# A change to a kernel

A Trainium2 kernel in raw Bass. Each change is traced through the code before it is run; then its result is given, and at the end why.

## The inputs

From the reference program:

~~~python
D_MODEL = 1024
BATCH = 1
SEQ = 512
DEPTH = 1
CHUNK = 64
N_META = 16
Q_BLOCK = 128
HEAD_DIM = 64
N_HEADS_FOX = 8
N_HEADS_SB = 8
WIDTH_FOX = N_HEADS_FOX * HEAD_DIM
WIDTH_SB = N_HEADS_SB * HEAD_DIM
D_FF = 2816
CONV_WIDTH = 3
EPS = 1e-6
SPLIT_SIZES = (WIDTH_FOX, WIDTH_FOX, WIDTH_FOX, N_HEADS_FOX,
               WIDTH_SB, WIDTH_SB, WIDTH_SB, D_MODEL, D_MODEL)
PROJ_WIDTH = sum(SPLIT_SIZES)
SPLIT_POINTS = tuple(sum(SPLIT_SIZES[:i + 1]) for i in range(len(SPLIT_SIZES) - 1))
PLE_DIM = 256
GLA_HEADS = 4
GLA_DK = 128
GLA_DV = 256
GLA_LOWRANK = 16
GLA_TAU = 16.0
GLA_CHUNK = 64
DSA_HEADS = 8
DSA_LATENT = 128
IDX_HEADS = 8
IDX_DIM = 64
TOPK_MAX = 256
REL_BUCKETS = 32
REL_MAX_DIST = 128
IN_SIZES = (
    GLA_HEADS * GLA_DK,
    GLA_HEADS * GLA_DK,
    GLA_HEADS * GLA_DV,
    GLA_HEADS * GLA_DV,
    GLA_LOWRANK,
    DSA_HEADS * DSA_LATENT,
    DSA_LATENT,
    IDX_HEADS * IDX_DIM,
    IDX_DIM,
    IDX_HEADS,
    2 * D_MODEL,
)
def setup_inputs(seed=0):
    out = dict(first_inputs(seed))
    for name, value in second_inputs(seed + 1).items():
        if name != "x":
            out[name + "_2"] = value
    return out
def setup_inputs(seed=0):
    import zlib
    import numpy as np
    out = dict(_drawn_inputs(seed))
    spreads = {}
    factors = {'conv_b': 3.174,
     'ffn1_norm_2': 4.269,
     'mix_norm_2': 2.676,
     'gla_alpha_b_2': 7.122,
     'gla_out_norm_2': 6.235,
     'ckv_norm_2': 8.0,
     'ffn2_norm_2': 5.075,
     'ple_norm_2': 8.0}
    for name, (base, spread) in spreads.items():
        noise = np.random.default_rng([zlib.crc32(name.encode()), seed]).standard_normal(out[name].shape)
        drawn = base * np.exp(spread * noise) if base else spread * noise
        out[name] = __import__('jax').numpy.asarray(drawn.astype(out[name].dtype))
    for name, factor in factors.items():
        out[name] = (out[name] * factor).astype(out[name].dtype)
    return out
~~~

## The kernel

This version passes the check below. Parts that the changes do not touch are left out, as marked.

~~~python
import math
from contextlib import ExitStack
import numpy as np
import concourse.bass as bass
from concourse import mybir
F32 = mybir.dt.float32
F32R = mybir.dt.float32r
I32 = mybir.dt.int32
ALU = mybir.AluOpType
ACT = mybir.ActivationFunctionType
AX = mybir.AxisListType
P = 128
D = 1024
KC = D // P
META = 16
SEQ = 512
T1 = SEQ + META
HALF = T1 // 2
BANK = 512
FF = 2816
FC = FF // P
# ... lines 22 to 30 left out
U_WOUT = U_O + 4
U_UP = U_WOUT + 4
U_DOWN = U_UP + FC
U_END1 = U_DOWN + FC // 2
U_F1I = U_END1
U_F1O = U_F1I + FC
U_GQK = U_F1O + FC // 2
U_GV = U_GQK + 4
U_SPC = U_GV + 4
U_GR = U_SPC + 2
U_MG1 = U_GR + 4
U_GLAO = U_MG1 + 4
U_IQ = U_GLAO + 4
U_DQ = U_IQ + 2
U_MG2 = U_DQ + 4
U_DSAO = U_MG2 + 4
U_MIXO = U_DSAO + 4
U_F2I = U_MIXO + 4
U_F2O = U_F2I + FC
U_PLEG = U_F2O + FC // 2
U_PLEP = U_PLEG + 4
U_END = U_PLEP + 1
(G_PRE, G_MIX, G_FFN, G_POST, G_F1, G_MIX2, G_GLA, G_F2, G_PLE, G_FIN) = range(0, 80, 8)
# ... lines 54 to 58 left out
C_N = C_BF + 1
class Count:
    def __init__(self, eng, sem):
        self.eng, self.sem, self.n, self.turn = eng, sem, 0, 0
# ... lines 63 to 66 left out
    def wait(self, value=None):
        self.eng.wait_ge(self.sem, self.turn + (self.n if value is None else value))
    def enter(self, turns_done, per_turn):
        self.first, self.per = self.n, per_turn
        self.turn = turns_done * per_turn
    def leave(self, turns):
        assert self.n == self.first + self.per
        self.n, self.turn = self.first + self.per * turns, 0
# ... lines 75 to 94 left out
def layout(v):
    w = v["w_in"][0]
    units = std_units(w, run_of(0, 8)) + row_units(w, 1024)
# ... lines 98 to 126 left out
             v["ffn2_norm_2"][0], v["ple_norm_2"][0], v["final_norm_2"]]
    cvec = np.concatenate([columns(a) for a in gains] + [columns(v["ckv_norm_2"][0]), columns(v["gla_alpha_b_2"][0])]
                          + [columns(v["conv_w"][0][t]) for t in range(3)] + [columns(v["conv_b"][0]), bf], axis=1)
# ... lines 130 to 136 stand in the diff
    with ExitStack() as ctx:
        signals = {}
        def sig(name):
            if name not in signals:
                signals[name] = ctx.enter_context(nc.semaphore(name))
            return signals[name]
        place = {"at": 16512}
        def at(name, shape, dt=F32, offset=None):
            size = int(np.prod(shape[1:])) * 4
            if offset is None:
                offset = place["at"]
                place["at"] += (size + 31) // 32 * 32
            return nc.alloc_sbuf_tensor_at(name, list(shape), dt, offset=offset)
# ... lines 150 to 153 left out
        x_at = place["at"]
        xhi = at("xhi", [P, KC, T1], F32R)
        xlo = at("xlo", [P, KC, T1], F32R)
        arena = place["at"]
        place["at"] += 2 * FC * SEQ * 4
        ident = at("ident", [P, P])
        masks_at = place["at"]
        masks = at("masks", [P, 3 * P + META])
        cv = at("cv", [P, C_N])
# ... lines 163 to 166 left out
        temp = place["at"]
# ... lines 168 to 173 left out
        one_col = small[:, 0:1]
# ... lines 175 to 181 left out
        def bank(i, n=1):
            return ps[:, i * BANK:(i + n) * BANK]
# ... lines 184 to 214 left out
        sb_l = [at(f"sb_l{i}", [P, BANK], offset=att + 2048 * i) for i in range(2)]
        sb_p = [at(f"sb_p{i}", [P, BANK], offset=att + 4096 + 2048 * i) for i in range(2)]
        sb_a = [at(f"sb_a{i}", [P, BANK], offset=att + 8192 + 2048 * i) for i in range(2)]
# ... lines 218 to 224 stand in the diff
        root = [at(f"root{i}", [P, T1], offset=temp + 4 * T1 * (5 + i)) for i in range(3)]
        hhi = at("hhi", [P, FC, SEQ], F32R, offset=arena)
        hlo = at("hlo", [P, FC, SEQ], F32R, offset=arena + 4 * FC * SEQ)
# ... lines 228 to 233 stand in the diff
        gqk = at("gqk", [P, 8, SEQ], offset=arena)
        gvt = at("gvt", [P, 4, D], offset=arena + 16384)
# ... lines 236 to 270 left out
        dl = [at(f"dl{i}", [P, SEQ], offset=temp + 2048 * i) for i in range(3)]
        dpt = [at(f"dpt{i}", [P, SEQ], offset=temp + 6144 + 2048 * i) for i in range(2)]
        dst_ = at("dst", [P, 3, 32], offset=temp + 10240)
# ... lines 274 to 280 stand in the diff
        iwt = per[:, 0:32]
        m8 = per[:, 32:40]
# ... lines 283 to 287 left out
        DI = [(j, hd) for j in range(4) for hd in range(8)]
        ND = len(DI)
# ... lines 290 to 357 left out
        def pair(ap):
            return ap.rearrange("p (c n) -> p c n", c=2)
        def norm_places(n):
            T, at_ = NORMS[n]
            if T == T1:
# ... lines 363 to 373 stand in the diff
            sp.dma_start(cv[:], cvec).then_inc(sig("gains_in"), 16)
            for q in range(4):
# ... lines 376 to 416 left out
        def _(act):
            step = Count(act, sig("act_step"))
            norms, roots = [1], [1]
            def weights_hi(b, pair, first=False):
                act.wait_ge(sig(f"raw_ready{b}"), pair * 16 + 16 * b)
                if not first:
                    act.wait_ge(sig("unit_done"), pair * 2 + (b - 1))
                nc.scalar.copy(whi[b][:], raw[b][:]).then_inc(sig("hi_done"), 1)
            def hi_of(u):
                if u < n_units:
                    weights_hi(u % 2, u // 2, u < 2)
            def rsqrt_of(total, share):
                n = roots[0]
                roots[0] += 1
                y = root[n % 2][:, 0:total.shape[-1]]
                nc.scalar.activation(y, total, ACT.Ln, bias=eps_col, scale=share).then_inc(sig("log_done"), 1)
                act.wait_ge(sig("log_done"), n + 1)
                nc.scalar.activation(y, y, ACT.Exp, scale=-0.5).then_inc(sig("root_done"), 1)
# ... lines 435 to 441 stand in the diff
                    dst = sq[k % 2]
                    if n in BY_PE:
                        if k >= 2:
                            act.wait_ge(sig("sq_used"), 7 * BY_PE.index(n) + k - 1)
                    elif k == 0:
                        dst = sq_sum
                    elif k >= 3:
                        act.wait_ge(sig("sq_added"), 7 * BY_ADDING.index(n) + k - 2)
                    nc.scalar.activation(dst[:, 0:T], view(k), ACT.Square).then_inc(sig("sq_done"), 1)
                if late is not None:
                    hi_of(late)
# ... lines 453 to 464 stand in the diff
            act.dma_start(fw0[:], fw).then_inc(sig("fw_in"), 16)
            act.dma_start(ident[:], ident_c).then_inc(sig("ident_in"), 16)
# ... lines 467 to 595 left out
            for m in range(8):
# ... lines 597 to 600 left out
                for c in (m, 8 + m):
                    nc.scalar.activation(gates[:, c, :], gates[:, c, :], ACT.Sigmoid).then_inc(sig("gate_on"), 1)
                act.wait_ge(sig("y_sum"), m + 1)
                nc.scalar.copy(yhi[:, m, :], yt[2 * (m % 2)][:]).then_inc(sig("y_hi"), 1)
            for u in range(U_WOUT, U_UP - 1):
# ... lines 606 to 612 stand in the diff
                act.wait_ge(sig("gate_ready"), i + (done + 1))
                if not first:
                    act.wait_ge(sig("prod"), i + done)
                return func(i)
            def conv_gate(i):
                nc.scalar.activation(gact[:], cg[:], ACT.Gelu_apprx_tanh).then_inc(sig("gate_act"), 1)
            def hidden_hi(i, unit0, done):
                b = (unit0 + 1) % 2
                weights_hi(b, i + ((unit0 + 1 - b) // 2 + 1))
                act.wait_ge(sig("prod"), i + (done + 1))
                nc.scalar.copy(hhi[:, bass.ds(i * 2, 2), :], cvl[:]).then_inc(sig("hid_hi"), 1)
            hidden_act(0, True, U_UP, 0, conv_gate)
            hidden_hi(0, U_UP, 0)
            with act.Fori(1, FC // 2) as i:
                hidden_act(i, False, U_UP, 0, conv_gate)
# ... lines 628 to 655 stand in the diff
            act.dma_start(relb[:], rel_bias).then_inc(sig("aux_in"), 16)
# ... lines 657 to 663 stand in the diff
                    act.wait_ge(sig("evac2"), u - U_GQK)
            def side_out(u0, c, dst, src, func, scale=1.0):
                if c % 2 == 0:
                    act.wait_ge(sig("side_half"), (0 if u0 == U_GR else 4) + c // 2 + 1)
                    nc.scalar.activation(dst, src, func, scale=scale).then_inc(sig("side_out"), 1)
# ... lines 669 to 772 left out
            for n in range(ND + 3):
# ... lines 774 to 784 left out
                                         accum_out=dst_[:, 1, n:n + 1]).then_inc(sig("da_exp"), 1)
                m = n - 3
# ... lines 787 to 816 stand in the diff
                if k >= 3:
                    act.wait_ge(sig("sq_added"), 7 * BY_ADDING.index(8) + k - 2)
                nc.scalar.activation(sq[k % 2][:, 0:SEQ] if k else sq_sum[:, 0:SEQ], hview(k), ACT.Square
                                     ).then_inc(sig("sq_done"), 1)
# ... lines 821 to 830 left out
        def _(dve):
            step = Count(dve, sig("dve_step"))
            norms, roots = [1], [1]
            vec = nc.vector
            def add_square(n, k):
                T, _ = NORMS[n]
                dve.wait_ge(sig("sq_done"), 8 * n + k + 1)
                if k >= 2:
                    dve.wait_ge(sig("sq_added"), 7 * BY_ADDING.index(n) + k - 1)
                vec.tensor_tensor(sq_sum[:, 0:T], sq_sum[:, 0:T], sq[k % 2][:, 0:T], ALU.add
                                  ).then_inc(sig("sq_added"), 1)
            def refined(total, share, done=None):
# ... lines 843 to 853 left out
                if done is not None:
                    ins.then_inc(sig(done), 1)
                    dve.wait_ge(sig(done), 1)
# ... lines 857 to 859 left out
                return y
            def norm():
# ... lines 862 to 868 stand in the diff
                        if k >= 3:
                            dve.wait_ge(sig("x_ready"), base + k - 2)
                        vec.scalar_tensor_tensor(out=nt[k % 3][:, 0:T], in0=view(k),
                                                 scalar=cv[:, gain + k:gain + k + 1], in1=scale,
# ... lines 873 to 882 stand in the diff
                        if k >= 3:
                            dve.wait_ge(sig("res_ready"), base + k - 2)
                        step.up(vec.scalar_tensor_tensor(out=nt[k % 3][:, 0:T], in0=mix[:, k, 0:T],
                                                         scalar=cv[:, gain + k:gain + k + 1], in1=scale,
                                                         op0=ALU.mult, op1=ALU.mult))
                    if k >= 1:
                        step.wait(step.n - (1 if k < KC else 0))
# ... lines 890 to 895 stand in the diff
            dve.wait_ge(sig("gains_in"), 16)
            for k in range(KC):
                dve.wait_ge(sig("xhi_ready"), k + 1)
                vec.scalar_tensor_tensor(out=xlo[:, k, :], in0=h[:, k, :], scalar=cv[:, G_PRE + k:G_PRE + k + 1],
                                         in1=xhi[:, k, :].bitcast(F32), op0=ALU.mult, op1=ALU.subtract
                                         ).then_inc(sig("x_ready"), 1)
# ... lines 902 to 1127 left out
                vec.tensor_tensor(cvl[:], cvl[:], gact[:], ALU.mult).then_inc(sig("prod"), 1)
# ... lines 1129 to 1136 left out
            step.leave(FC // 2 - 1)
            for m in range(KC):
                if m < KC - 1:
# ... lines 1140 to 1162 stand in the diff
                                      hhi[:, bass.ds(i * 2, 2), :].bitcast(F32), ALU.subtract
                                      ).then_inc(sig("hid_lo"), 1)
                one(0, True)
                with dve.Fori(1, FC // 2) as i:
                    one(i, False)
                for m in range(KC):
                    if m < KC - 1:
                        dve.wait_ge(sig("down_done"), (KC - 1) * layer + m + 1)
                    else:
# ... lines 1172 to 1183 stand in the diff
                    dve.wait_ge(sig("evac2"), u - U_GQK)
                src = pair(bank(2 * (u % 2), 2)) if src is None else src
                if scale is None:
# ... lines 1187 to 1198 left out
            first, second = bank(2 * (u % 2)), bank(2 * (u % 2) + 1)
# ... lines 1200 to 1202 left out
            first, second = bank(2 * (u % 2)), bank(2 * (u % 2) + 1)
# ... lines 1204 to 1211 left out
            scale = refined(bank(1), 1.0 / P)
# ... lines 1213 to 1293 left out
            for k in range(9):
                if k < 8:
                    if k % 2 == 0:
                        scale = refined(bank(4 + k // 2), 1.0 / 256)
# ... lines 1298 to 1317 left out
                vec.tensor_tensor(gc, gc, pair(bank(2 * (u % 2), 2)), ALU.mult).then_inc(sig("evac2"), 1)
# ... lines 1319 to 1348 left out
            for n in range(ND + 3):
# ... lines 1350 to 1370 left out
                m = n - 3
                if 0 <= m < ND:
# ... lines 1373 to 1379 stand in the diff
                dve.wait_ge(sig("unit_done"), u + 1)
                dve.wait_ge(sig("evac2"), u - U_GQK)
# ... lines 1382 to 1387 left out
                vec.tensor_tensor(tc_[:], tc_[:], g1[:, 2 * c:2 * c + 2, :], ALU.add).then_inc(sig("my_ready"), 1)
                dve.wait_ge(sig("my_hi"), c + 1)
                vec.tensor_tensor(myl[:, 2 * c:2 * c + 2, :], tc_[:], myh[:, 2 * c:2 * c + 2, :].bitcast(F32),
                                  ALU.subtract).then_inc(sig("my_lo"), 1)
            for c in range(4):
                u = U_MIXO + c
# ... lines 1394 to 1410 stand in the diff
                else:
                    dve.wait_ge(sig("unit_done"), U_PLEP + 1)
                step.up(vec.tensor_tensor(sgp[:, m, :], sgp[:, m, :], bank(m), ALU.mult))
                step.wait()
                vec.tensor_tensor(hview(m), hview(m), sgp[:, m, :], ALU.add).then_inc(sig("ple_added"), 1)
            scale = refined(bank(4)[:, 0:4], 1.0 / D, "out_scale")
# ... lines 1417 to 1421 left out
        def _(pe):
            mm = nc.tensor.matmul
            norms = [1]
            def tile_products(slot, tile, places, xh, xl, first, last):
                cols = slice(tile * P, (tile + 1) * P)
                for p_, (w, xx) in enumerate(((whi, xh), (whi, xl), (wlo, xh))):
                    for dst, tok in places:
                        ins = mm(dst, w[slot][:, cols], xx(tok), start=first and p_ == 0, stop=last and p_ == 2,
                                 skip_group_check=True)
                return ins
            def places_of(b, c, T):
                if T == T1:
# ... lines 1434 to 1447 stand in the diff
            def norm():
                n = norms[0]
                norms[0] += 1
                T, _ = NORMS[n]
# ... lines 1452 to 1459 stand in the diff
                    pe.wait_ge(sig("sq_done"), 8 * n + k + 1)
                    for tok in parts:
                        ins = mm(total[:, tok], one_col.to_broadcast([P, P]), sq[k % 2][:, tok],
                                 start=(k == 0), stop=(k == KC - 1))
                    ins.then_inc(sig("sq_used" if k < KC - 1 else "total_done"), 1)
# ... lines 1465 to 1470 left out
            def v_tile(u0, j, k, banks):
                w = (u0 + k // 4) % 2
                cols, tok = slice((k % 4) * BANK, (k % 4 + 1) * BANK), v_tokens(j)
# ... lines 1474 to 1616 left out
            for n in range(SB_STEPS):
# ... lines 1618 to 1659 left out
                if m >= 0:
# ... lines 1661 to 1670 left out
                    else:
                        for x_, (head, i, _) in enumerate(SBI[m]):
                            col = 0 if x_ == 0 else BANK - P * (i + 1)
                            to = P * x_
# ... lines 1675 to 1711 left out
            norm()
            def up_pair(i, unit0, T, done, first=False, x_base=None):
# ... lines 1714 to 1735 stand in the diff
                        if freed is not None:
                            pe.wait_ge(sig(freed), pairs - (1 if freed == "hid_hi" else 0))
# ... lines 1738 to 1765 left out
            with pe.Fori(1, FC // 2) as i:
                up_pair(i, U_UP, T1, 0)
# ... lines 1768 to 1782 stand in the diff
                    pe.wait_ge(sig("lo_done"), i + (u0 + 1))
                    if wait_out:
                        pe.wait_ge(sig("evac2"), i + (u0 - 1 - U_GQK))
                    unit(b, SEQ, xh, xl, base, x_sig=x_sig)
                peel = 2 if x_base is not None else 0
                for q in range(peel):
                    one((u0 + q) % 2, q, False, x_base if q == 0 else None)
# ... lines 1790 to 1796 stand in the diff
            mm(bank(5)[0:8, 0:P], relb[:], bucket[:, BANK:BANK + P], start=True, stop=True
               ).then_inc(sig("brow_done"), 1)
            pe.wait_ge(sig("evac2"), U_GR - U_GQK)
# ... lines 1800 to 1820 left out
            def side_left(u0, c):
                if c % 2:
                    pe.wait_ge(sig("evac2"), u0 + c // 2 + 1 - U_GQK)
                else:
                    pe.wait_ge(sig("side_out"), (0 if u0 == U_GR else 4) + c // 2 + 1)
            def side_tiles(u0, first, last, bank_of, before):
                for t in range(first, last):
                    u, c, k = u0 + t // UT, t // KC, t % KC
                    if t % UT == 0:
                        pe.wait_ge(sig("lo_done"), u + 1)
# ... lines 1831 to 1837 stand in the diff
                side_tiles(U_GR, first, last, gr_bank, lambda c: c - 1 if c >= 3 else None)
            pe.wait_ge(sig("iw_ready"), 1)
            gr_tiles(0, UT)
            pe.wait_ge(sig("decay_x"), 1)
            for q in range(1, NG + 4):
# ... lines 1843 to 1872 left out
                if 0 <= m < NG and GI[m][1] == 8:
# ... lines 1874 to 1878 left out
                    d, xs = sd[hd % 2], sx[hd % 2]
# ... lines 1880 to 1893 left out
            for i in range(4):
                u = U_MG1 + i
                pe.wait_ge(sig("lo_done"), u + 1)
                if i == 2:
                    pe.wait_ge(sig("gy_ready"), 7)
# ... lines 1899 to 1905 stand in the diff
            units(U_GLAO, 4, gyh, gyl)
            units(U_IQ, 2, xhi, xlo)
            def beside_indexer(c):
                side_tiles(U_DQ, KC * c, KC * (c + 1), lambda c: bank(4 + c % 4), lambda c: c - 4 if c >= 4 else None)
            beside_indexer(0)
            pe.wait_ge(sig("evac2"), U_DQ - U_GQK)
            for m in range(24):
# ... lines 1913 to 1925 left out
            for n in range(ND + 3):
# ... lines 1927 to 1948 left out
                if 0 <= m < ND:
                    j, hd = DI[m]
                    pe.wait_ge(sig("da_pt"), m + 1)
                    if m >= 2:
                        pe.wait_ge(sig("da_lo"), m - 1)
                    for b in range(j + 1):
                        ins = mm(bank(6 + m % 2)[:, 0:P], ckvt[:, b, :], dpt[m % 2][:, b * P:(b + 1) * P],
# ... lines 1956 to 1982 stand in the diff
                                        lambda tok: phi[:, kk, tok], lambda tok: plo[:, kk, tok], kk == 0, kk == 1)
                ins.then_inc(sig("ple_done" if m < KC - 1 else "unit_done"), 1)
            def turn(j, k):
# ... lines 1986 to 2006 left out
def shape_constants():
    r, c = np.arange(P)[:, None], np.arange(P)[None, :]
    q = np.arange(META)[None, :]
    late = r - (P - META)
# ... lines 2011 to 2022 left out
    return np.eye(P, dtype=np.float32), masks.astype(np.float32), packed, onehot
# ... lines 2024 to 2042 left out
~~~

## The check

Each version is built for the chip and then run in the instruction-level simulator with its race detector on. The run must end, and the outputs must be finite and agree with the reference within bounds. A version can fail by a data race, a semaphore race, a deadlock, NaN or inf, wrong values, a read of memory that it has not written, or a refusal by the build. The simulator fills memory that was never written with NaN and refuses most reads of bytes that still belong to an earlier tile. The race detector takes semaphore waits and drains, with what follows from them, as order. Queue order serves between TensorE's matmuls and transposes, except in the row-tile case below; on another engine it does not order a compute instruction's write after an earlier compute instruction's read, whatever the distance. It also counts as data races, when nothing orders them, two engines on one PSUM bank and 32-partition quadrant, reads included; two matmuls from different row tiles of one tiling mode into one bank and quadrant; and two Pool instructions in which different Q7 cores both read or both write the same 16 partitions, the cores being counted from each operand's start partition. A wait on an engine's compute instruction covers its earlier compute instructions. Most reads of SBUF or PSUM bytes last written under another tensor's name are refused, padding included.

## Change 1, to the kernel above

~~~diff
--- before.py
+++ after.py
@@ -130,7 +130,8 @@
     ident, masks, gmask, onehot = shape_constants()
     fw = np.concatenate([fw, np.tile(masks[0:META, P:P + META], (8, 1))], axis=1)
     return {"wstream": stream, "h0": h0, "fw": fw, "cvec": cvec,
-            "alpha_w": v["gla_alpha_w_2"][0], "rel_bias": v["rel_bias_2"], "p2": v["p_2"],
+            "alpha_w": v["gla_alpha_w_2"][0], "rel_bias": v["rel_bias_2"],
+            "p2": np.ascontiguousarray(v["p_2"][0, 0].T.reshape(2, P, SEQ).transpose(1, 0, 2)),
             "ident_c": ident, "masks_c": masks, "gmask_c": gmask, "onehot_c": onehot}
 def build(nc, wstream, h0, fw, cvec, alpha_w, rel_bias, p2, ident_c, masks_c, gmask_c, onehot_c, out):
     n_units = wstream.shape[0]
@@ -218,7 +219,9 @@
         yhi, ylo = xhi, xlo
         mix1 = at("mix1", [P, KC, T1], offset=arena)
         yt = [at(f"yt{i}", [P, T1], offset=temp + 4 * T1 * i) for i in range(4)]
-        mix = at("mix", [P, KC, T1], offset=x_at)
+        mix = at("mix", [P, KC, SEQ], offset=x_at)
+        x2hi = at("x2hi", [P, KC, SEQ], F32R, offset=x_at)
+        x2lo = at("x2lo", [P, KC, SEQ], F32R, offset=x_at + 4 * KC * SEQ)
         sq = [at(f"sq{i}", [P, T1], offset=temp + 4 * T1 * i) for i in range(2)]
         nt = [at(f"nt{i}", [P, T1], offset=temp + 4 * T1 * (2 + i)) for i in range(3)]
         sq_sum = at("sq_sum", [P, T1], offset=temp + 4 * T1 * 8)
@@ -228,6 +231,8 @@
         cg = at("cg", [P, 2, SEQ], offset=temp)
         gact = at("gact", [P, 2, SEQ], offset=temp + 4096)
         cvl = at("cvl", [P, 2, SEQ], offset=temp + 8192)
+        fold = at("fold", [P, SEQ], offset=temp + 12672)
+        sqa = at("sqa", [P, KC, SEQ], offset=arena + 24576)
         fin = at("fin", [P, KC, SEQ], offset=arena)
         outb = [at(f"outb{i}", [P, D], offset=arena + 4 * KC * SEQ + 4096 * i) for i in range(4)]
         assert room >= 19008, room
@@ -274,7 +279,7 @@
         myh = at("myh", [P, 8, SEQ], F32R, offset=arena + 49152)
         myl = at("myl", [P, 8, SEQ], F32R, offset=arena + 65536)
         dt_ = [at(f"dt{i}", [P, 2, SEQ], offset=temp + 4096 * i) for i in range(2)]
-        pin = at("pin", [P, 4, 256], offset=arena + 16384)
+        pin = at("pin", [P, 2, SEQ], offset=arena + 16384)
         phi = at("phi", [P, 2, SEQ], F32R, offset=arena + 20480)
         plo = at("plo", [P, 2, SEQ], F32R, offset=arena + 24576)
         sgp = at("sgp", [P, 8, SEQ], offset=arena + 32768)
@@ -363,11 +368,12 @@
                 scale = regions[:, at_, LO:LO + T1]
                 return scale, [slice(0, HALF), slice(HALF, T1)]
             return bank(at_), [slice(0, SEQ)]
-        up0, f1, g2_, pl = U_UP % 2, U_F1I % 2, U_GQK % 2, U_PLEG % 2
+        up0, f1, g2_, f2 = U_UP % 2, U_F1I % 2, U_GQK % 2, U_F2I % 2
         NORMS = [(T1, 2), (T1, 2 * up0), (T1, 2 * (1 - up0)), (SEQ, 2 * (1 - f1)), (SEQ, 2 * (1 - f1) + 1),
-                 (SEQ, 2 * (1 - g2_)), (SEQ, 4), (SEQ, 2 * (1 - pl))]
-        BY_PE = [2, 4]
-        BY_ADDING = [1, 3, 5, 6, 7, 8]
+                 (SEQ, 2 * (1 - g2_)), (SEQ, 2 * (1 - f2) + 1), (SEQ, 6)]
+        BY_PE = [2]
+        BY_ADDING = [1, 3, 4, 5, 6, 7, 8]
+        FOLDED = [4, 6, 7]
         block = ctx.enter_context(nc.Block())
         @block.sync
         def _(sp):
@@ -435,7 +441,7 @@
             def squares(view, T, wait_source, late=None):
                 n = norms[0]
                 norms[0] += 1
-                if n not in (2, 4):
+                if n != 2:
                     nc.scalar.preload_act_table_set("natural_log_exp_and_others")
                 for k in range(KC):
                     wait_source(k)
@@ -453,12 +459,20 @@
                 act.wait_ge(sig("total_done"), n + 1)
                 total, _ = norm_places(n)
                 rsqrt_of(total, 1.0 / D)
-            def split_x(base, T, late=None):
+            def split_x(turn, x, T):
                 for k in range(KC):
-                    if k == KC // 2 and late is not None:
-                        hi_of(late)
-                    act.wait_ge(sig("nt_ready"), base - KC + k + 1)
-                    nc.scalar.copy(xhi[:, k, 0:T], nt[k % 3][:, 0:T]).then_inc(sig("xhi_ready"), 1)
+                    act.wait_ge(sig("nt_ready"), turn * KC + k + 1)
+                    nc.scalar.copy(x[:, k, 0:T], nt[k % 3][:, 0:T]).then_inc(sig("xhi_ready"), 1)
+            def raw_x(gain, source, before):
+                for k in range(KC):
+                    act.wait_ge(sig(source), before(k))
+                    nc.scalar.activation(x2hi[:, k, :], hview(k), ACT.Copy, scale=cv[:, gain + k:gain + k + 1]
+                                         ).then_inc(sig("xhi_ready"), 1)
+                    nc.scalar.activation(sqa[:, k, :], hview(k), ACT.Square).then_inc(sig("sq_done"), 1)
+            def folded_root(n):
+                norms[0] += 1
+                act.wait_ge(sig("total_done"), n + 1)
+                rsqrt_of(norm_places(n)[0], 1.0 / D)
             for q in range(4):
                 act.dma_start(raw[0][:, q * BANK:(q + 1) * BANK], wstream[0][:, q * BANK:(q + 1) * BANK]
                               ).then_inc(sig(f"first_in{q}"), 16)
@@ -606,7 +620,7 @@
                 hi_of(u + 2)
             squares(lambda k: mix1[:, k, :], T1, lambda k: act.wait_ge(sig("mix_ready"), k // 2 + 1), U_UP + 1)
             squares(lambda k: h[:, k, :], T1, lambda k: act.wait_ge(sig("res_ready"), k + 1))
-            split_x(8, T1)
+            split_x(0, xhi, T1)
             def hidden_act(i, first, unit0, done, func):
                 b = unit0 % 2
                 weights_hi(b, i + ((unit0 - b) // 2 + 1))
@@ -628,28 +642,26 @@
                 hidden_hi(i, U_UP, 0)
             for u in range(U_DOWN, U_END1 - 1):
                 hi_of(u + 2)
-            squares(lambda k: mix[:, k, 0:SEQ], SEQ, lambda k: act.wait_ge(sig("down_evac"), k + 1), U_END1 + 1)
+            squares(lambda k: mix[:, k, :], SEQ, lambda k: act.wait_ge(sig("down_evac"), k + 1), U_END1 + 1)
             hview = lambda k: h[:, k, META:T1]
-            squares(hview, SEQ, lambda k: act.wait_ge(sig("res_ready"), KC + k + 1))
-            split_x(2 * KC, SEQ)
-            def swiglu(unit0, layer):
+            raw_x(G_F1, "res_ready", lambda k: KC + k + 1)
+            def swiglu(unit0, layer, n):
                 done = layer * (FC // 2)
-                b = unit0 % 2
                 def silu(i):
-                    nc.scalar.activation(gact[:], pair(bank(2 * b, 2)), ACT.Silu).then_inc(sig("gate_act"), 1)
-                def one(i, first):
-                    weights_hi(b, i + ((unit0 - b) // 2 + 1))
-                    act.wait_ge(sig("unit_done"), i * 2 + (unit0 + 1))
-                    if not first:
-                        act.wait_ge(sig("prod"), i + done)
-                    silu(i)
+                    nc.scalar.activation(gact[:], cg[:], ACT.Silu).then_inc(sig("gate_act"), 1)
+                hi_of(unit0 + 2)
+                hi_of(unit0 + 3)
+                folded_root(n)
+                act.wait_ge(sig("gate_ready"), done + 1)
+                silu(0)
+                act.wait_ge(sig("prod"), done + 1)
+                nc.scalar.copy(hhi[:, 0:2, :], cvl[:]).then_inc(sig("hid_hi"), 1)
+                with act.Fori(1, FC // 2) as i:
+                    hidden_act(i, False, unit0, done, silu)
                     hidden_hi(i, unit0, done)
-                one(0, True)
-                with act.Fori(1, FC // 2) as i:
-                    one(i, False)
                 for u in range(unit0 + FC, unit0 + FC + FC // 2 - 1):
                     hi_of(u + 2)
-            swiglu(U_F1I, 1)
+            swiglu(U_F1I, 1, 4)
             squares(hview, SEQ, lambda k: act.wait_ge(sig("down_evac"), KC + k + 1), U_GQK + 1)
             act.wait_ge(sig("unit_done"), U_GQK)
             act.dma_start(bucket[:], onehot_c).then_inc(sig("aux_in"), 16)
@@ -657,7 +669,7 @@
             act.dma_start(aw[:], alpha_w).then_inc(sig("aux_in"), 16)
             act.dma_start(ga_m[:].bitcast(mybir.dt.int32), gmask_c[:, 0:P]).then_inc(sig("aux_in"), 16)
             act.dma_start(gb_m[:].bitcast(mybir.dt.int32), gmask_c[:, P:7 * P // 4]).then_inc(sig("aux_in"), 16)
-            split_x(3 * KC, SEQ)
+            split_x(1, x2hi, SEQ)
             def in_order(u):
                 act.wait_ge(sig("unit_done"), u + 1)
                 if u > U_GQK:
@@ -787,30 +799,30 @@
                 if 0 <= m < ND:
                     j, hd = DI[m]
                     act.wait_ge(sig("da_o"), m + 1)
-                    nc.scalar.copy(xhi[:, hd, j * P:(j + 1) * P], bank(6 + m % 2)[:, 0:P]).then_inc(sig("da_hi"), 1)
+                    nc.scalar.copy(x2hi[:, hd, j * P:(j + 1) * P], bank(6 + m % 2)[:, 0:P]).then_inc(sig("da_hi"), 1)
             for u in range(U_DSAO, U_F2I - 1):
                 hi_of(u + 2)
                 if u < U_MIXO:
                     i = u - U_DSAO
                     act.wait_ge(sig("my_ready"), i + 1)
                     nc.scalar.copy(myh[:, 2 * i:2 * i + 2, :], dt_[i % 2][:]).then_inc(sig("my_hi"), 1)
-            squares(hview, SEQ, lambda k: act.wait_ge(sig("evac2"), U_MIXO - U_GQK + k // 2 + 1),
-                    U_F2I + 1)
-            split_x(4 * KC, SEQ)
-            swiglu(U_F2I, 2)
-            squares(hview, SEQ, lambda k: act.wait_ge(sig("down_evac"), 2 * KC + k + 1), U_PLEG + 1)
-            act.wait_ge(sig("unit_done"), U_PLEG)
-            act.dma_start(pin[:], p2[0, 0].rearrange("(j p) n -> p j n", p=P)).then_inc(sig("p_in"), 16)
-            split_x(5 * KC, SEQ)
-            for k in range(2):
-                act.wait_ge(sig("p_turned"), k + 1)
-                nc.scalar.copy(phi[:, k, :], bank(4 + k)).then_inc(sig("p_hi"), 1)
+            nc.scalar.preload_act_table_set("natural_log_exp_and_others")
+            raw_x(G_F2, "evac2", lambda k: U_MIXO - U_GQK + k // 2 + 1)
+            hi_of(U_F2I + 1)
+            swiglu(U_F2I, 2, 6)
+            nc.scalar.preload_act_table_set("natural_log_exp_and_others")
+            raw_x(G_PLE, "down_evac", lambda k: 2 * KC + k + 1)
+            hi_of(U_PLEG + 1)
+            act.dma_start(pin[:], p2).then_inc(sig("p_in"), 16)
+            folded_root(7)
+            act.wait_ge(sig("p_in"), 16)
+            nc.scalar.copy(phi[:], pin[:]).then_inc(sig("p_hi"), 1)
             for u in range(U_PLEG, U_PLEP):
                 hi_of(u + 2)
                 i = u - U_PLEG
-                act.wait_ge(sig("unit_done"), u + 1)
-                nc.scalar.activation(sgp[:, 2 * i:2 * i + 2, :], pair(bank(2 * (u % 2), 2)), ACT.Sigmoid
-                                     ).then_inc(sig("pg_evac"), 1)
+                act.wait_ge(sig("pg_ready"), i + 1)
+                sg = sgp[:, 2 * i:2 * i + 2, :]
+                nc.scalar.activation(sg, sg, ACT.Sigmoid).then_inc(sig("pg_evac"), 1)
             nc.scalar.preload_act_table_set("natural_log_exp_and_others")
             for k in range(KC):
                 act.wait_ge(sig("ple_added"), k + 1)
@@ -862,7 +874,25 @@
                 total, _ = norm_places(norms[0])
                 norms[0] += 1
                 return refined(total, 1.0 / D)
-            def make_x(view, gain, T, base):
+            def raw_low(gain, k, base):
+                dve.wait_ge(sig("xhi_ready"), base + k + 1)
+                vec.scalar_tensor_tensor(out=x2lo[:, k, :], in0=hview(k), scalar=cv[:, gain + k:gain + k + 1],
+                                         in1=x2hi[:, k, :].bitcast(F32), op0=ALU.mult, op1=ALU.subtract
+                                         ).then_inc(sig("x_ready"), 1)
+            def folded_norm(n):
+                done = 7 * BY_ADDING.index(n)
+                for k in range(1, KC):
+                    dve.wait_ge(sig("sq_done"), 8 * n + k + 1)
+                    if k >= 2:
+                        dve.wait_ge(sig("sq_added"), done + k - 1)
+                    vec.tensor_tensor(sqa[:, 0, :], sqa[:, 0, :], sqa[:, k, :], ALU.add).then_inc(sig("sq_added"), 1)
+                y = norm()
+                vec.tensor_copy(fold[:], y).then_inc(sig("fold_ready"), 1)
+                dve.wait_ge(sig("fold_ready"), FOLDED.index(n) + 1)
+            def by_fold(dst, src):
+                scale = fold[:].rearrange("p (a n) -> p a n", a=1).to_broadcast([P, 2, SEQ])
+                return vec.tensor_tensor(dst, pair(src), scale, ALU.mult)
+            def make_x(view, gain, T, base, xh=xhi, xl=xlo):
                 scale = norm()
                 for k in range(KC + 1):
                     if k < KC:
@@ -873,10 +903,10 @@
                                                  op0=ALU.mult, op1=ALU.mult).then_inc(sig("nt_ready"), 1)
                     if k >= 1:
                         dve.wait_ge(sig("xhi_ready"), base + k)
-                        vec.tensor_tensor(xlo[:, k - 1, 0:T], nt[(k - 1) % 3][:, 0:T],
-                                          xhi[:, k - 1, 0:T].bitcast(F32), ALU.subtract
+                        vec.tensor_tensor(xl[:, k - 1, 0:T], nt[(k - 1) % 3][:, 0:T],
+                                          xh[:, k - 1, 0:T].bitcast(F32), ALU.subtract
                                           ).then_inc(sig("x_ready"), 1)
-            def add_normed(gain, T, first_token, base, mix=mix):
+            def add_normed(gain, T, first_token, base, mix, low=None):
                 scale = norm()
                 for k in range(KC + 1):
                     if k < KC:
@@ -890,6 +920,11 @@
                         hk = h[:, k - 1, first_token:first_token + T]
                         vec.tensor_tensor(hk, hk, nt[(k - 1) % 3][:, 0:T], ALU.add
                                           ).then_inc(sig("res_ready"), 1)
+                    if low is not None and k >= 2:
+                        low(k - 2)
+                if low is not None:
+                    low(KC - 1)
+            hview = lambda k: h[:, k, META:T1]
             step.up(vec.memset(small[:, 0:1], 1.0))
             step.up(vec.memset(small[:, 1:2], -1.0))
             vec.memset(small[:, 2:3], EPS).then_inc(sig("cols_ready"), 1)
@@ -1140,23 +1175,27 @@
                     dve.wait_ge(sig("down_done"), m + 1)
                 else:
                     dve.wait_ge(sig("unit_done"), U_END1)
-                vec.tensor_copy(mix[:, m, 0:SEQ], bank(m)).then_inc(sig("down_evac"), 1)
+                vec.tensor_copy(mix[:, m, :], bank(m)).then_inc(sig("down_evac"), 1)
                 if m >= 2:
                     add_square(3, m - 1)
             add_square(3, KC - 1)
             dve.wait_ge(sig("down_evac"), KC)
-            add_normed(G_POST, SEQ, META, KC)
-            hview = lambda k: h[:, k, META:T1]
-            dve.wait_ge(sig("res_ready"), 2 * KC)
-            make_x(hview, G_F1, SEQ, 2 * KC)
+            add_normed(G_POST, SEQ, META, KC, mix, lambda k: raw_low(G_F1, k, 2 * KC))
+            folded_norm(4)
             def swiglu(unit0, layer):
                 done = layer * (FC // 2)
-                b = 1 - unit0 % 2
                 def one(i, first):
+                    gate, value = (2, 3) if first else (unit0 % 2, 1 - unit0 % 2)
+                    dve.wait_ge(sig("unit_done"), i * 2 + (unit0 + 1))
+                    if not first:
+                        dve.wait_ge(sig("gate_act"), i + done)
+                    by_fold(cg[:], bank(2 * gate, 2)).then_inc(sig("gate_ready"), 1)
                     dve.wait_ge(sig("unit_done"), i * 2 + (unit0 + 2))
                     dve.wait_ge(sig("hid_lo"), i + done)
+                    by_fold(cvl[:], bank(2 * value, 2)).then_inc(sig("val_ready"), 1)
+                    dve.wait_ge(sig("val_ready"), i + (done + 1))
                     dve.wait_ge(sig("gate_act"), i + (done + 1))
-                    vec.tensor_tensor(cvl[:], gact[:], pair(bank(2 * b, 2)), ALU.mult).then_inc(sig("prod"), 1)
+                    vec.tensor_tensor(cvl[:], cvl[:], gact[:], ALU.mult).then_inc(sig("prod"), 1)
                     dve.wait_ge(sig("prod"), i + (done + 1))
                     dve.wait_ge(sig("hid_hi"), i + (done + 1))
                     vec.tensor_tensor(hlo[:, bass.ds(i * 2, 2), :], cvl[:],
@@ -1172,12 +1211,17 @@
                         dve.wait_ge(sig("unit_done"), unit0 + FC + FC // 2)
                     vec.scalar_tensor_tensor(out=hview(m), in0=bank(m), scalar=0.5, in1=hview(m),
                                              op0=ALU.mult, op1=ALU.add).then_inc(sig("down_evac"), 1)
-                    if m >= 2:
-                        add_square(3 + 2 * layer, m - 1)
-                add_square(3 + 2 * layer, KC - 1)
+                    if layer == 2 and m >= 1:
+                        raw_low(G_PLE, m - 1, 5 * KC)
+                    elif layer == 1 and m >= 2:
+                        add_square(5, m - 1)
+                if layer == 2:
+                    raw_low(G_PLE, KC - 1, 5 * KC)
+                else:
+                    add_square(5, KC - 1)
                 dve.wait_ge(sig("down_evac"), KC * (layer + 1))
             swiglu(U_F1I, 1)
-            make_x(hview, G_MIX2, SEQ, 3 * KC)
+            make_x(hview, G_MIX2, SEQ, 3 * KC, x2hi, x2lo)
             def out_of(u, dst, scale=None, src=None, last=True):
                 dve.wait_ge(sig("unit_done"), u + 1)
                 if u > U_GQK:
@@ -1373,7 +1417,7 @@
                     j, hd = DI[m]
                     dve.wait_ge(sig("da_hi"), m + 1)
                     xs = slice(j * P, (j + 1) * P)
-                    vec.tensor_tensor(xlo[:, hd, xs], bank(6 + m % 2)[:, 0:P], xhi[:, hd, xs].bitcast(F32),
+                    vec.tensor_tensor(x2lo[:, hd, xs], bank(6 + m % 2)[:, 0:P], x2hi[:, hd, xs].bitcast(F32),
                                       ALU.subtract).then_inc(sig("da_lo"), 1)
             for c in range(4):
                 u = U_DSAO + c
@@ -1394,17 +1438,20 @@
                 hc = h[:, 2 * c:2 * c + 2, META:T1]
                 dve.wait_ge(sig("unit_done"), u + 1)
                 vec.tensor_tensor(hc, hc, pair(bank(2 * (u % 2), 2)), ALU.add).then_inc(sig("evac2"), 1)
-                for k in range(1, KC):
-                    if c == (2 if k < 6 else 3):
-                        add_square(6, k)
-            dve.wait_ge(sig("evac2"), U_F2I - U_GQK)
-            make_x(hview, G_F2, SEQ, 4 * KC)
+                dve.wait_ge(sig("evac2"), u - U_GQK + 1)
+                for k in (2 * c, 2 * c + 1):
+                    raw_low(G_F2, k, 4 * KC)
+            folded_norm(6)
             swiglu(U_F2I, 2)
-            make_x(hview, G_PLE, SEQ, 5 * KC)
-            for k in range(2):
-                dve.wait_ge(sig("p_hi"), k + 1)
-                vec.tensor_tensor(plo[:, k, :], bank(4 + k), phi[:, k, :].bitcast(F32), ALU.subtract
-                                  ).then_inc(sig("p_lo"), 1)
+            folded_norm(7)
+            for i in range(4):
+                u = U_PLEG + i
+                dve.wait_ge(sig("unit_done"), u + 1)
+                by_fold(sgp[:, 2 * i:2 * i + 2, :], bank(2 * (u % 2), 2)).then_inc(sig("pg_ready"), 1)
+                if i == 0:
+                    dve.wait_ge(sig("p_hi"), 1)
+                    vec.tensor_tensor(plo[:], pin[:], phi[:].bitcast(F32), ALU.subtract).then_inc(sig("p_lo"), 1)
+            dve.wait_ge(sig("pg_evac"), 4)
             for m in range(KC):
                 if m < KC - 1:
                     dve.wait_ge(sig("ple_done"), m + 1)
@@ -1434,14 +1481,14 @@
                     r = regions[:, 2 * b + c, :]
                     return [(r[:, LO:BANK], slice(0, HALF)), (r[:, BANK:BANK + HALF], slice(HALF, T1))]
                 return [(bank(2 * b + c), slice(0, SEQ))]
-            def unit(b, T, xh, xl, x_base=None, chunks=2, x_sig="x_ready"):
+            def unit(b, T, xh, xl, x_base=None, chunks=2, x_sig="x_ready", to=None):
                 order = [(c, k) for c in range(chunks) for k in range(KC)]
                 if x_base is not None:
                     order = [(c, k) for k in range(KC) for c in range(2)]
                 for c, k in order:
                     if x_base is not None and c == 0:
                         pe.wait_ge(sig(x_sig), x_base + k + 1)
-                    ins = tile_products(b, 2 * k + c, places_of(b, c, T),
+                    ins = tile_products(b, 2 * k + c, places_of(b if to is None else to, c, T),
                                         lambda tok: xh[:, k, tok], lambda tok: xl[:, k, tok],
                                         k == 0, k == KC - 1)
                 ins.then_inc(sig("unit_done"), 1)
@@ -1452,8 +1499,9 @@
                 total, parts = norm_places(n)
                 if n in BY_ADDING:
                     pe.wait_ge(sig("sq_added"), 7 * (BY_ADDING.index(n) + 1))
+                    src = sqa[:, 0, :] if n in FOLDED else sq_sum
                     for tok in parts:
-                        ins = mm(total[:, tok], one_col.to_broadcast([P, P]), sq_sum[:, tok], start=True, stop=True)
+                        ins = mm(total[:, tok], one_col.to_broadcast([P, P]), src[:, tok], start=True, stop=True)
                     ins.then_inc(sig("total_done"), 1)
                     return
                 for k in range(KC):
@@ -1714,22 +1762,35 @@
                 b = unit0 % 2
                 pe.wait_ge(sig("lo_done"), i * 2 + (unit0 + 1))
                 if not first:
-                    pe.wait_ge(sig("gate_ready" if T == T1 else "gate_act"), i + done)
+                    pe.wait_ge(sig("gate_ready"), i + done)
                 unit(b, T, xhi, xlo, x_base)
                 pe.wait_ge(sig("lo_done"), i * 2 + (unit0 + 2))
                 if not first:
-                    pe.wait_ge(sig("val_ready" if T == T1 else "prod"), i + done)
+                    pe.wait_ge(sig("val_ready"), i + done)
                 else:
                     pe.wait_ge(sig("x_ready"), x_base + KC)
                 unit(1 - b, T, xhi, xlo)
+            def raw_pair(unit0, x_base, order):
+                b, seen = unit0 % 2, set()
+                for q, k in order:
+                    if ("unit", q) not in seen:
+                        pe.wait_ge(sig("lo_done"), unit0 + q + 1)
+                    if k not in seen:
+                        pe.wait_ge(sig("x_ready"), x_base + k + 1)
+                    seen |= {("unit", q), k}
+                    for c in range(2):
+                        ins = tile_products((b + q) % 2, 2 * k + c, places_of(2 + q, c, SEQ), lambda tok: x2hi[:, k, tok],
+                                            lambda tok: x2lo[:, k, tok], k == 0, k == KC - 1)
+                    if k == KC - 1:
+                        ins.then_inc(sig("unit_done"), 1)
             def down(unit0, layer):
                 pairs, up_b = (layer + 1) * (FC // 2), (unit0 - FC) % 2
                 if layer == 0:
                     free = [(range(4 * up_b, 4 * up_b + 4), "gate_ready"),
                             (range(4 - 4 * up_b, 8 - 4 * up_b), "val_ready")]
                 else:
-                    free = [(range(4, 8), "hid_hi"), (range(2 * up_b, 2 * up_b + 2), "gate_act"),
-                            (range(2 - 2 * up_b, 4 - 2 * up_b), "prod")]
+                    free = [(range(4, 8), "hid_hi"), (range(2 * up_b, 2 * up_b + 2), "gate_ready"),
+                            (range(2 - 2 * up_b, 4 - 2 * up_b), "val_ready")]
                 all_free = [(range(KC), None)]
                 def two(b, j, first, last):
                     for m, freed in [(m, f) for banks, f in (free if first else all_free) for m in banks]:
@@ -1768,15 +1829,28 @@
             down(U_DOWN, 0)
             pe.wait_ge(sig("down_evac"), 4)
             norm()
-            norm()
-            def swiglu(unit0, layer):
-                done = layer * (FC // 2)
-                up_pair(0, unit0, SEQ, done, True, KC * (layer + 1 if layer == 1 else 4))
-                with pe.Fori(1, FC // 2) as i:
-                    up_pair(i, unit0, SEQ, done)
+            pe.wait_ge(sig("down_evac"), KC)
+            def swiglu(unit0, layer, order):
+                done, b = layer * (FC // 2), unit0 % 2
+                def units_of_pair(i, after):
+                    pe.wait_ge(sig("lo_done"), i * 2 + (unit0 + 1))
+                    if after:
+                        pe.wait_ge(sig("gate_ready"), i + done)
+                    unit(b, SEQ, x2hi, x2lo)
+                    pe.wait_ge(sig("lo_done"), i * 2 + (unit0 + 2))
+                    if after:
+                        pe.wait_ge(sig("val_ready"), i + done)
+                    else:
+                        pe.wait_ge(sig("fold_ready"), layer)
+                    unit(1 - b, SEQ, x2hi, x2lo)
+                raw_pair(unit0, 2 * KC * layer, order)
+                norm()
+                units_of_pair(1, False)
+                with pe.Fori(2, FC // 2) as i:
+                    units_of_pair(i, True)
                 down(unit0 + FC, layer)
-                pe.wait_ge(sig("down_evac"), KC * layer + 4)
-            swiglu(U_F1I, 1)
+            swiglu(U_F1I, 1, [(q, k) for k in range(4) for q in range(2)] + [(q, k) for q in range(2) for k in range(4, KC)])
+            pe.wait_ge(sig("down_evac"), KC + 4)
             norm()
             def units(u0, n, xh, xl, x_base=None, x_sig="x_ready"):
                 def one(b, i, wait_out, base=None):
@@ -1790,7 +1864,7 @@
                 with pe.Fori(peel // 2, n // 2) as i:
                     for q in range(2):
                         one((u0 + q) % 2, i * 2 + q, True)
-            units(U_GQK, U_GR - U_GQK, xhi, xlo, 3 * KC)
+            units(U_GQK, U_GR - U_GQK, x2hi, x2lo, 3 * KC)
             pe.wait_ge(sig("aux_in"), 80)
             pe.wait_ge(sig("x_ready"), 4 * KC)
             mm(bank(4)[0:8], relb[:], bucket[:, 0:BANK], start=True, stop=True)
@@ -1831,7 +1905,7 @@
                     if k == 0 and before(c) is not None:
                         side_left(u0, before(c))
                     ins = tile_products(u % 2, 2 * k + c % 2, [(bank_of(c), slice(0, SEQ))],
-                                        lambda tok: xhi[:, k, tok], lambda tok: xlo[:, k, tok], k == 0, k == KC - 1)
+                                        lambda tok: x2hi[:, k, tok], lambda tok: x2lo[:, k, tok], k == 0, k == KC - 1)
                     if k == KC - 1:
                         ins.then_inc(sig("side_half" if c % 2 == 0 else "unit_done"), 1)
             def gr_tiles(first, last):
@@ -1899,7 +1973,7 @@
                 for c in range(2):
                     for k in range(KC):
                         ins = tile_products(u % 2, 2 * k + c, [(bank(2 * i + c), slice(0, SEQ))],
-                                            lambda tok: xhi[:, k, tok], lambda tok: xlo[:, k, tok],
+                                            lambda tok: x2hi[:, k, tok], lambda tok: x2lo[:, k, tok],
                                             k == 0, k == KC - 1)
                 ins.then_inc(sig("unit_done"), 1)
             pe.wait_ge(sig("gy_lo"), 8)
@@ -1956,27 +2030,23 @@
                                  start=(b == 0), stop=(b == j))
                     ins.then_inc(sig("da_o"), 1)
             pe.wait_ge(sig("da_max"), ND)
-            units(U_DSAO, 4, xhi, xlo, ND - KC, "da_lo")
+            units(U_DSAO, 4, x2hi, x2lo, ND - KC, "da_lo")
             pe.wait_ge(sig("my_lo"), 4)
             units(U_MIXO, 4, myh, myl)
+            swiglu(U_F2I, 2, [(q, k) for q in range(2) for k in range(KC)])
+            pe.wait_ge(sig("lo_done"), U_PLEG + 1)
+            pe.wait_ge(sig("down_evac"), 2 * KC + 4)
+            unit(U_PLEG % 2, SEQ, x2hi, x2lo, 5 * KC)
+            pe.wait_ge(sig("down_evac"), 3 * KC)
             norm()
-            swiglu(U_F2I, 2)
-            norm()
-            pe.wait_ge(sig("lo_done"), U_PLEG + 1)
-            unit(U_PLEG % 2, SEQ, xhi, xlo, 5 * KC)
-            pe.wait_ge(sig("p_in"), 16)
-            for k in range(2):
-                for j in range(4):
-                    ins = nc.tensor.transpose(bank(4 + k)[:, j * P:(j + 1) * P], pin[:, j, k * P:(k + 1) * P], ident[:])
-                ins.then_inc(sig("p_turned"), 1)
             for u in range(U_PLEG + 1, U_PLEP):
                 pe.wait_ge(sig("lo_done"), u + 1)
                 if u >= U_PLEG + 2:
-                    pe.wait_ge(sig("pg_evac"), u - U_PLEG - 1)
-                unit(u % 2, SEQ, xhi, xlo)
+                    pe.wait_ge(sig("pg_ready"), u - U_PLEG - 1)
+                unit(u % 2, SEQ, x2hi, x2lo)
             pe.wait_ge(sig("lo_done"), U_PLEP + 1)
-            pe.wait_ge(sig("pg_evac"), 4)
-            pe.wait_ge(sig("p_lo"), 2)
+            pe.wait_ge(sig("pg_ready"), 4)
+            pe.wait_ge(sig("p_lo"), 1)
             for m in range(KC):
                 for kk in range(2):
                     ins = tile_products(U_PLEP % 2, kk * KC + m, [(bank(m), slice(0, SEQ))],
~~~

### Trace

1. Hunks in order.
   - Host `p2` is pre-transposed to [P, 2, SEQ].
   - `mix` becomes [P, KC, SEQ], and `x2hi`, `x2lo` are placed at `x_at` and `x_at + 16384`.
   - `fold` is added at temp+12672 and `sqa` at arena+24576. `pin` is reshaped.
   - `NORMS` 6 and 7 move banks. `BY_PE` is [2], `BY_ADDING` gains 4, and `FOLDED` is [4, 6, 7].
   - ACT: `squares` preload test, `split_x(turn, x, T)`, new `raw_x`, `folded_root`, a new `swiglu`, `da_hi` into `x2hi`, and a new PLE tail.
   - DVE: `raw_low`, `folded_norm`, `by_fold`, `make_x` with targets, `add_normed` with `low`, swiglu with the fold, `da_lo` into `x2lo`, and a PLE tail with `pg_ready`.
   - PE: `to`, `raw_pair`, the norm source, a new swiglu, and `x2hi/x2lo` in `units(U_GQK…)`, `side_tiles`, the MG1 tiles, `units(U_DSAO…)` and PLEG. The transposes are gone.

2. Norm numbering. ACT consumes norms 1 (mix1), 2 (h), 3 (mix), 4 (F1, folded), 5 (MIX2), 6 (F2), 7 (PLE) and 8 (final). `raw_x` does not advance `norms`; `folded_root` does. At n=4 the wait is `total_done >= 5`. `folded_norm(4)` waits `sq_done >= 8*4+k+1`, from 34 to 40, and ACT raises 33 to 40 in `raw_x`. The PE waits `sq_added >= 7*(2+1) = 21`: norms 1, 3 and 4 give 7 each. The counts agree.

3. `xhi_ready` in layer 1. The first norm gives 8 and `split_x(0, xhi, T1)` gives 16. `raw_low(G_F1, k, 16)` waits 17+k, which `raw_x` raises after `res_ready >= 9+k`. In `add_normed`, `res_ready` for k-1 is issued in trip k before `low(k-2)`, so trips k=2 and k=8 and the closing `low(7)` all find their producers issued. There is no cycle.

4. Can `x2hi[k]` be written while `mix[k]` is still read? Both start at `x_at` with stride SEQ, so chunk k is the same bytes. The DVE read of `mix[k]` is covered by `step.wait` before that chunk's `res_ready`. ACT's own square of it is covered through `sq_done`, then the DVE add, then `res_ready`. `x2lo` spans x_at+16384..32768, over old `xhi` and `xlo`, whose last PE readers were the layer 0 up pairs; `unit_done >= U_END1` lies behind `down_evac`. Ordered.

5. Banks in layer 1. `raw_pair` uses `places_of(2+q, c, SEQ)`: q=0 gives banks 4 and 5, q=1 gives 6 and 7, after `down_evac >= 8`. Norm 4's total is in bank 2*(1-f1)+1. `units_of_pair(1, False)` writes banks 2b and 2b+1 first, then waits `fold_ready >= 1` before banks 2(1-b), which hold that total. `fold_ready` comes after `refined` has read it, and that read follows ACT's `Ln` of it. From i=2, `gate_ready >= 2+11 = 13` covers pair 1's read. Closed.

6. Weight slots. `raw_pair` raises `unit_done` at (0,7) and then at (1,7). `hi_of(unit0+2)` needs unit0 done and `hi_of(unit0+3)` needs unit0+1. In the Fori at i=1, `weights_hi` names unit0+4, needing unit0+2, which the PE reaches without anything later from ACT. The middle trip i=5 and last trip i=10 keep the same offsets. The low-half producer's lines are left out. No cycle shows.

7. `cg`, `cvl`, `gact`. For i=1 the `cg` write waits `gate_act >= 12`, so silu(0) has read it. The `cvl` write waits `hid_lo >= 12`, after `hid_hi`. ACT's silu(i) waits `prod >= i+done`, so `gact` is free. `down` frees banks by `gate_ready` and `val_ready` at 22, and banks 4 to 7 by `hid_hi >= 21`. Consistent.

8. `fold` at temp+12672..14720 lies on `root[1]` (temp+2112*6 = 12672). If y is `root[1]`, the copy is onto itself, element for element; if y is `root[0]`, `cvl` (up to 12288) overlaps it only after the `fold_ready` wait. After norms 4 and 6 the next root is after the swiglu; after norm 7 it is the final norm's, behind the last `by_fold` read. Harmless.

9. `sqa` spans arena+24576..40960, which is `hhi` chunks 12 to 19. At `raw_x(G_PLE, "down_evac", …)`, k=0 starts after bank 0 is evacuated, while the PE is still in the last down unit. That unit reads chunks 20 and 21, bytes 40960..45056, just beyond `sqa`; the earlier units are complete because matmuls complete in order, as the Trainium skill's "TensorE: Matmul & The Clock Gate" says. Closed as far as the printed lines show.

10. Second-block x. After swiglu 1, `split_x(1, x2hi, SEQ)` writes `x2hi` and `make_x(hview, G_MIX2, SEQ, 3 * KC, x2hi, x2lo)` writes `x2lo`. All 32768 bytes from `x_at` are now last written under those names. Which readers follow? GQK, GV and SPC through `units(U_GQK, …, x2hi, x2lo, 3 * KC)`: moved. GR and DQ through `side_tiles`: moved. MG1: moved. DSAO: moved, with its writers `da_hi` and `da_lo`.

11. One reader remains: after `units(U_GLAO, 4, gyh, gyl)` stands `units(U_IQ, 2, xhi, xlo)`. It lies between the hunk ending at old line 1905 and the next at 1956, so no hunk touches it. No printed line rebinds `xhi`: it is still `at("xhi", [P, KC, T1], F32R)` at `x_at`.
    - `unit(b, SEQ, xh, xl)` reads `xhi[:, k, 0:512]`, bytes x_at+2112*k up to +2048. For k=0 these are `x2hi[:, 0, :]`'s bytes under another name.
    - For k=1 it is 2112..4160, straddling chunks 1 and 2 of `x2hi`. For k=7, 14784..16832 runs into `x2lo`.
    - `xlo` starts at 16896. Its k=7 ends at 33728, past the 32768 bytes rewritten, onto leftovers.

12. Could the IQ read be of bytes rewritten as `xhi`? Printed writers of `xhi` and `xlo` after layer 0 are none: `split_x` writes the given tensor, and `da_hi` comes later and writes `x2hi`. The read is therefore refused on its first matmul; if it were allowed, indexer queries would use shifted columns and selection would be wrong.

13. The later tail, briefly. `raw_low(G_F2, k, 32)` and `raw_pair`'s x_base 2*8*2 = 32 match. PLEG waits from 40 match `raw_low(G_PLE, …, 5*KC)`. `pg_ready` guards banks 0 to 3 for PLEG+2 and +3. PLEG and norm 7 (bank 6) follow `down_evac` 20 and 24. `plo` overlies `sqa` chunks 0 and 1, but is written after `folded_norm(7)`. No fault there.

14. Weighing: the stale `xhi`/`xlo` operands of the indexer's query unit are met on every schedule, before anything in the second swiglu. No printed race or cycle precedes them. The forecast is that the simulator refuses this read as bytes belonging to another tensor; wrong values is the lesser alternative.

Verdict before the run: it reads memory that it has not written, or goes out of bounds (chance of passing: 3 in 100).

### Result

The version read memory that it had not written, or went out of bounds.

~~~text
RuntimeError: Attempt to read data for sbuf tensor xhi_56 (id: 13) accessed memory that's potentially conflicting with
  - x2hi_111 (line 150, 
~~~

## Trying a fix

Step 11 found this fault: the message's tensor xhi_56, which conflicts with x2hi_111, is the operand of units(U_IQ, 2, xhi, xlo), the one reader that the change left under the old names. The message is cut after "line 150". The repair must hand that call x2hi and x2lo, whose bytes make_x and split_x wrote.

~~~diff
--- before.py
+++ after.py
@@ -1979,5 +1979,5 @@
             pe.wait_ge(sig("gy_lo"), 8)
             units(U_GLAO, 4, gyh, gyl)
-            units(U_IQ, 2, xhi, xlo)
+            units(U_IQ, 2, x2hi, x2lo)
             def beside_indexer(c):
                 side_tiles(U_DQ, KC * c, KC * (c + 1), lambda c: bank(4 + c % 4), lambda c: c - 4 if c >= 4 else None)
~~~

The indexer's query units then read the bytes under the names and the stride of SEQ with which they were last written, and no wait or count changes. Other readers in the second block are already moved. The risk is a second fault in the second swiglu or the PLE tail, which this run may not have reached: an ordering of fold, sqa or a bank that rests on left-out lines. Chance of passing: 77 in 100.

The patched version passed the check.

The run confirms that the stale operands were the fault that stopped the first run, and that no second fault hid behind them in the simulator; the patched version was not run on a chip. The patch cures the fault: readers and writers now share one name and one stride. It adds no wait and gives up nothing of the change. No other printed second-block reader needs mending.

## Why change 1 failed

The rule is the check's: most reads of bytes last written under another tensor's name are refused, this one among them. The message prints no instruction, but the patch changes only the `units(U_IQ, ...)` call and passes, so the refused read was in that call; which of its matmuls made it is not shown. In the kernel before the change the same line was safe because `split_x` and `make_x` still wrote `xhi` and `xlo`. A chip would be harmed (not run): by the code's offsets, the indexer's queries would be built from shifted columns.

The trace in hindsight. The forecast was right. Step 11 decided it: it found the one second-block reader outside every hunk and counted its bytes, and step 12 excluded a later `xhi` writer among the printed lines. One small slip is in step 13, "PLEG waits from 40": the base is 5 * 8 = 40, but the first wait is `x_base + k + 1` = 41; the match with `raw_low` stands. Step 8 weighs only `root[0]` and `root[1]` as y: three `root` buffers are placed, and the body of `refined`, which would show which of them it returns, is left out. Step 6 leaves the low-half producer open, and step 9 closes only on printed lines. The patched version changes just the U_IQ line and passes, so it settles those doubts for the simulator.

To carry over. When a change gives a buffer a second name over the same bytes, list every reader of the old name in the whole kernel, unchanged lines included, and check which name last wrote the bytes each one reads.
